# A change to a kernel

A Trainium2 kernel in raw Bass. Each change is traced through the code before it is run; then its result is given, and at the end why.

## The inputs

From the reference program:

~~~python
D_MODEL = 1024
BATCH = 1
SEQ = 1024
DEPTH = 2
DEC_BATCH = 1
DEC_SEQ = 32
PAST_LEN = 512
CHUNK = 64
Q_BLOCK = 128
D_HEAD = 64
H_A = (D_MODEL // 2) // D_HEAD
B_WIDTH = D_MODEL // 2
G_B = 4
B_CHUNK = 128
H_C = (D_MODEL // 2) // D_HEAD
KV_C = max(1, H_C // 4)
H_IDX = 4
D_IDX = 64
TOPK_MAX = 256
D_D = D_MODEL // 2
CONV_W = 3
D_FF = 4 * D_MODEL
N_EVEN = (DEPTH + 1) // 2
N_ODD = DEPTH // 2
EPS = 1e-6
NEG = -1e30
EVEN_SPLITS = (H_A * D_HEAD, H_A * D_HEAD, H_A * D_HEAD, B_WIDTH, B_WIDTH)
ODD_SPLITS = (H_C * D_HEAD, KV_C * D_HEAD, KV_C * D_HEAD, H_IDX * D_IDX, D_IDX, H_IDX, D_D, D_D, D_D)
EVEN_IN = sum(EVEN_SPLITS)
ODD_IN = sum(ODD_SPLITS)
MIX_OUT = H_A * D_HEAD + B_WIDTH
kernel_name = 'hybrid_streaming_encoder_step'
_drawn_inputs = setup_inputs
def setup_inputs(seed: int = 0) -> dict:
    key = jax.random.key(seed)
    ks = iter(jax.random.split(key, 32))
    def nrm(shape, scale=1.0):
        return jax.random.normal(next(ks), shape, jnp.float32) * scale
    def gain(shape):
        return 1.0 + 0.05 * nrm(shape)
    return {
        'x_prompt': nrm((BATCH, SEQ, D_MODEL)),
        'x_sample': nrm((DEC_BATCH, DEC_SEQ, D_MODEL)),
        'cache_a_k': nrm((N_EVEN, DEC_BATCH, PAST_LEN, H_A, D_HEAD)),
        'cache_a_v': nrm((N_EVEN, DEC_BATCH, PAST_LEN, H_A, D_HEAD)),
        'cache_c_k': nrm((N_ODD, DEC_BATCH, PAST_LEN, KV_C, D_HEAD)),
        'cache_c_v': nrm((N_ODD, DEC_BATCH, PAST_LEN, KV_C, D_HEAD)),
        'cache_c_kidx': nrm((N_ODD, DEC_BATCH, PAST_LEN, D_IDX)),
        'state_d_conv': nrm((N_ODD, DEC_BATCH, CONV_W - 1, D_D)),
        'norm_mix_g': gain((DEPTH, D_MODEL)),
        'norm_ffn_g': gain((DEPTH, D_MODEL)),
        'w_in_even': nrm((N_EVEN, D_MODEL, EVEN_IN), D_MODEL ** -0.5),
        'gq_a': gain((N_EVEN, D_HEAD)),
        'gk_a': gain((N_EVEN, D_HEAD)),
        'g_b': gain((N_EVEN, B_WIDTH)),
        'ws_b': nrm((N_EVEN, G_B, B_CHUNK, B_CHUNK), B_CHUNK ** -0.5),
        'bs_b': gain((N_EVEN, G_B, B_CHUNK)),
        'w_out_even': nrm((N_EVEN, MIX_OUT, D_MODEL), MIX_OUT ** -0.5),
        'w_in_odd': nrm((N_ODD, D_MODEL, ODD_IN), D_MODEL ** -0.5),
        'gq_c': gain((N_ODD, D_HEAD)),
        'gk_c': gain((N_ODD, D_HEAD)),
        'conv_w_d': nrm((N_ODD, CONV_W, D_D), CONV_W ** -0.5),
        'w_out_odd': nrm((N_ODD, MIX_OUT, D_MODEL), MIX_OUT ** -0.5),
        'w_ffn1': nrm((DEPTH, D_MODEL, D_FF), D_MODEL ** -0.5),
        'w_ffn2': nrm((DEPTH, D_FF, D_MODEL), D_FF ** -0.5),
    }
def setup_inputs(seed=0):
    import zlib
    import numpy as np
    out = dict(_drawn_inputs(seed))
    spreads = {}
    factors = {'gq_a': 4.208, 'gq_c': 8.0}
    for name, (base, spread) in spreads.items():
        noise = np.random.default_rng([zlib.crc32(name.encode()), seed]).standard_normal(out[name].shape)
        drawn = base * np.exp(spread * noise) if base else spread * noise
        out[name] = __import__('jax').numpy.asarray(drawn.astype(out[name].dtype))
    for name, factor in factors.items():
        out[name] = (out[name] * factor).astype(out[name].dtype)
    return out
~~~

## The kernel

This version passes the check below. Parts that the changes do not touch are left out, as marked.

~~~python
from contextlib import ExitStack
import concourse.bass as bass
from concourse import mybir
F32 = mybir.dt.float32
F32R = mybir.dt.float32r
BF16 = mybir.dt.bfloat16
I32 = mybir.dt.int32
ALU = mybir.AluOpType
ACT = mybir.ActivationFunctionType
P = 128
D = 1024
KT = D // P
TP, TS = 1024, 32
NT = TP + TS
NTT = 9
NCH, CH = 3, NT // 3
FF = 4096
PAST = 512
PT = PAST // P
HD = 64
NH = 8
EPS = 1e-6
NEG = -1e30
SC_UP = 2.0 ** 24
BIG = 2.0 ** 100
QC = 512
UN = 2048
EQ, EK, EV, EU, EVB = 0, 4, 8, 12, 16
OQ, OK, OV, OKI, OB, OC, OH = 0, 4, 5, 8, 9, 13, 17
NZ = 21
ODD_UNITS = [(896, 196), (768, 128), (0, 256), (256, 256), (512, 256),
             (1604, 256), (1860, 256), (2116, 256), (2372, 256), (1092, 256), (1348, 256)]
U_EIN, U_EOUT, U_F0, U_OIN, U_OOUT, U_F1 = 0, 10, 14, 46, 57, 61
J_N0 = 0
J_EIN = 1
E_UNITS = [0, 2, 4, 7, 9, 11, 13, 16, 22, 25]
E_COLS = [2048, 2304, 1536, 1792, 0, 256, 512, 768, 1024, 1280]
E_SVB, E_SQ, E_RQ, E_SK, E_RK = 6, 15, 18, 24, 27
J_EOUT = J_EIN + 31
J_F0 = J_EOUT + 8
J_OI = J_F0 + 160
J_OIN = J_OI + 3
J_OS = J_OIN + 10
J_OR = J_OIN + 15
J_OOUT = J_OIN + 24
J_F1 = J_OOUT + 8
NCHUNK = FF // 256
TOPK = 256
TOPK_S = (PAST + TS) // 4
SCORE0 = [0, 0, 0] + [sum(P * (b + 1) for b in range(2, n)) for n in range(3, 9)]
SC_S = sum(P * (b + 1) for b in range(2, 8))
def tok(i):
    return i * P, (P if i < 8 else TS)
def build_encoder(nc, dram):
    ctx = ExitStack()
    with ctx:
        base = (nc.sbuf_base + 31) // 32 * 32
        def at(name, offset, shape, dtype=F32):
            return nc.alloc_sbuf_tensor_at(name, shape, dtype, offset=base + offset)
        def sem(name):
            return ctx.enter_context(nc.semaphore(name))
        ZB = NT * 4
        o_z = 0
        o_h = o_z + NZ * ZB
        o_w = o_h + 2 * KT * ZB
        o_e = o_w + 6 * UN * 4
        o_f = o_e + (SC_S + PAST + TS) * 4
        Z = at("Z", o_z, [P, NZ, NT])
        xT = at("xT", o_z, [P, KT, NT])
        hid = at("hid", o_h + 4 * ZB, [P, 2, 2, 2, NT], F32R)
        rbuf = at("rbuf", o_h + 12 * ZB, [P, 2, NT])
        hz = at("hz", o_z + KT * ZB, [P, 6, 2, NT], F32R)
        sqt = at("sqt", o_z + 20 * ZB, [P, NT])
        h = at("h", o_h, [P, KT, 2, NT], F32R)
        stage = at("stage", o_w, [P, 2, UN])
        w_sp = at("w_sp", o_w + 2 * UN * 4, [P, 2, 2, UN], F32R)
# ... lines 77 to 88 left out
        G_MIX, G_FFN, G_QA, G_KA, G_VB, G_QC, G_KC, G_CW = 0, 16, 32, 33, 34, 38, 39, 40
# ... lines 90 to 110 left out
        PS = ctx.enter_context(nc.psum_tensor("PS", [P, 8, 512], F32))
        def psz(j):
            s = 3 * (j % 2)
            return PS[:, s:s + 3, 0:CH]
        def tri3(a):
            return a.rearrange("p (c n) -> p c n", c=NCH)
        spill = nc.dram_tensor("x_spill", [P, KT * NT], F32).ap()
        w_stage = [sem("w_stage0"), sem("w_stage1")]
        w_hi_done = sem("w_hi_done")
        w_split = sem("w_split")
        job_done = sem("job_done")
        set_free = [sem("set_free0"), sem("set_free1")]
# ... lines 123 to 150 left out
            def __init__(self, eng, s):
                self.eng, self.s, self.n, self.loop = eng, s, 0, 0
            def link(self, ins):
                self.mark(ins)
                self.sync()
            def mark(self, ins):
                self.n += 1
                ins.then_inc(self.s, 1)
            def sync(self):
                self.eng.wait_ge(self.s, self.n + self.loop)
            def begin(self, i, per):
                self.loop, self.first, self.per = i * per, self.n, per
            def end(self, times):
                assert self.n == self.first + self.per
                self.n, self.loop = self.first + self.per * times, 0
        def evacuated(eng, j, dj2=0):
            eng.wait_ge(set_free[j % 2], j // 2 + 1 + dj2)
        def out_start(eng, dst, src, **kw):
            eng.dma_start(dst, src, **kw).then_inc(out_dma, 16)
            outs[0] += 1
        def tile_ready(eng, blk, k):
            eng.wait_ge(h_ready, 8 * blk + k + 1)
        def gemm_tile(pe, j, slot, nk, wcol, wstep, m, rhs, dj2=0, blk=None, between=None, at_k=5, ks=range(KT)):
            if j >= 2:
                pe.wait_ge(set_free[j % 2], j // 2 + dj2)
            out = psz(j)
            for i, k in enumerate(ks[:nk]):
                if between is not None and i == at_k:
                    between()
                if blk is not None:
                    tile_ready(pe, blk, i)
                for n, (a, b) in enumerate(((0, 0), (0, 1), (1, 0))):
                    lhs = w_sp[:, slot, a, k * wstep + wcol:k * wstep + wcol + m]
                    for c in range(NCH):
                        mm = pe.matmul(out[0:m, c, :], lhs, rhs(k, b)[:, c * CH:(c + 1) * CH],
                                       start=(i == 0 and n == 0), stop=(i == nk - 1 and n == 2))
            mm.then_inc(job_done, 1)
        def ffn_h(k, b):
            return hz[:, k, b, :] if k < 6 else h[:, k - 6, b, :]
        def gemm_in_unit(pe, u, j, widths=(P, P), du=0, dj2=0, blk=None, rhs=lambda k, b: h[:, k, b, :]):
            pe.wait_ge(w_split, u + 1 + du)
            for t, m in enumerate(widths):
                gemm_tile(pe, j + t, u % 2, KT, t * P, 256, m, rhs, dj2,
                          blk if t == 0 else None)
        def pe_ffn(pe, u0, j0, blkh, c0, times):
            pe.wait_ge(w_split, u0 + 1)
            gemm_tile(pe, j0, u0 % 2, KT, 0, 256, P, ffn_h, blk=blkh)
            pe.wait_ge(ss_add, 7 * times)
            for b in range(2):
# ... lines 200 to 202 left out
            pe.matmul(PS[:, 6, 0:TS], ones[:, :], rstd[:, TP:NT], start=True, stop=True).then_inc(ss_done, 1)
            gemm_tile(pe, j0 + 1, u0 % 2, KT, P, 256, P, ffn_h)
            def chunk(c, first_up=True, du=0, dj2=0, dh=0):
                u, j = u0 + 2 * c + 1, j0 + 2 + 10 * c
                if first_up:
                    gemm_in_unit(pe, u, j, du=du, dj2=dj2, rhs=ffn_h)
                    u, j = u + 1, j + 2
                pe.wait_ge(w_split, u + 1 + du)
                pe.wait_ge(hid_ready, c0 + 2 * c + 2 + dh)
                for m in range(KT):
                    gemm_tile(pe, j + m, u % 2, 2, m * P, D, P, lambda k, b: hid[:, c % 2, k, b, :], dj2)
            with pe.Fori(0, 7) as i:
                for c in range(2):
# ... lines 216 to 223 left out
            def up(c, dj2=0, dt=0):
                j = j0 if c == 0 else j0 + 2 + 10 * (c - 1)
                for t in range(2):
                    n = c0 + 2 * c + t
                    evacuated(act, j + t, dj2)
                    x = rbuf[:, t, :]
                    act.activation(x, x, ACT.Square).then_inc(s_done, 1)
                    act.wait_ge(s_done, n + 1 + dt)
                    act.activation(hid[:, c % 2, t, 0, :], x, ACT.Copy).then_inc(hhi_done, 1)
# ... lines 233 to 237 left out
        def dve_ffn(dve, ch, j0, c0, times, last=True):
            dve.wait_ge(rt_done, 3 * times)
            ch.link(dve.reciprocal(rstd[:, :], rstd[:, :]))
            def low(c, t, dt=0):
                dve.wait_ge(hhi_done, c0 + 2 * c + t + 1 + dt)
                dve.tensor_tensor(hid[:, c % 2, t, 1, :], rbuf[:, t, :], hid[:, c % 2, t, 0, :].bitcast(F32),
                                  ALU.subtract).then_inc(hid_ready, 1)
            def up(c, dj2=0, dj=0, dt=0, last=True):
                j = j0 if c == 0 else j0 + 2 + 10 * (c - 1)
                for t in range(2):
                    dve.wait_ge(job_done, j + t + 1 + dj)
                    dve.scalar_tensor_tensor(tri3(rbuf[:, t, :]), psz(j + t), 0.0, tri3(rstd[:, :]), ALU.max,
                                             ALU.mult).then_inc(set_free[(j + t) % 2], 1)
                    if t == 0 or last:
                        low(c, t, dt)
            def down(c, dj2=0, dj=0, dt=0, low_of=None):
                j = j0 + 2 + 10 * c + (2 if c < 15 else 0)
                for m in range(KT):
                    dve.wait_ge(job_done, j + m + 1 + dj)
                    dve.tensor_tensor(tri3(xT[:, m, :]), psz(j + m), tri3(xT[:, m, :]),
                                      ALU.add).then_inc(set_free[(j + m) % 2], 1)
                    if m == 0 and low_of is not None:
                        low(low_of, 1, dt)
# ... lines 261 to 269 left out
        def x_tile_ready(eng, n, m):
            if n == 0:
                eng.wait_ge(xT_ready, NTT)
            else:
                evacuated(eng, {1: J_EOUT, 2: J_F0 + 152, 3: J_OOUT, 4: J_F1 + 152}[n] + m)
        NBLK = [0, 2, 3, 5]
        GAIN = [G_MIX, G_FFN, G_MIX + 8, G_FFN + 8]
        def act_pre_ffn(act, n):
            for k in range(KT):
                x_tile_ready(act, n, k)
                if k == 0:
# ... lines 281 to 289 left out
        def dve_pre_ffn(dve, n, j0):
            dve.wait_ge(x_back, 16 * (n // 2 + 1))
            for k in range(KT):
                dve.wait_ge(job_done, j0 + k + 1)
                dve.tensor_tensor(tri3(xT[:, k, :]), psz(j0 + k), tri3(xT[:, k, :]),
# ... lines 295 to 307 left out
        def act_x_sums(act):
# ... lines 309 to 316 left out
            act.wait_ge(vmix, 16)
            for k in range(KT):
                act.activation(h[:, k, 0, :], xT[:, k, :], ACT.Copy, scale=gv[:, G_MIX + k:G_MIX + k + 1]).then_inc(hi_done, 1)
                if k == 3:
# ... lines 321 to 325 left out
        def dve_x_lo(dve, ch):
            for k in range(KT):
                dve.wait_ge(hi_done, k + 1)
                dve.scalar_tensor_tensor(h[:, k, 1, :], xT[:, k, :], gv[:, G_MIX + k:G_MIX + k + 1],
                                         h[:, k, 0, :].bitcast(F32), ALU.mult, ALU.subtract).then_inc(h_ready, 1)
                if k == 4:
                    dve_x_diag(dve, ch)
        def dve_x_diag(dve, ch):
            dve.wait_ge(xss_done, NTT + 1)
            ch.link(dve.reciprocal(xss[:, 0, :], xss[:, 1, :]))
            for i in range(NTT):
                dve.tensor_scalar(diag[:, i, :], ident[:, :], xss[:, 0, i:i + 1], None, ALU.mult).then_inc(xd_done, 1)
        def pe_x_spread(pe):
            pe.wait_ge(xd_done, NTT)
            d = diag[:, :, :].rearrange("p i n -> p (i n)")
            for c in range(NCH):
                mm = pe.matmul(psz(J_N0)[:, c, :], ones[:, :], d[:, c * CH:(c + 1) * CH], start=True, stop=True)
            mm.then_inc(job_done, 1)
# ... lines 344 to 346 left out
        def act_n2(act):
            def high(k):
                act.activation(h[:, k, 0, :], xT[:, k, :], ACT.Copy, scale=gv[:, G_MIX + 8 + k:G_MIX + 9 + k]).then_inc(hi_done, 1)
            for k in range(KT):
                if k == 7:
                    act.wait_ge(job_done, J_F0 + 160)
# ... lines 353 to 367 left out
            def add(m):
                j = J_F0 + 152 + m
                dve.wait_ge(job_done, j + 1)
                dve.tensor_tensor(tri3(xT[:, m, :]), psz(j), tri3(xT[:, m, :]), ALU.add).then_inc(set_free[j % 2], 1)
            def low(k):
                dve.wait_ge(hi_done, 25 + N2_KS.index(k))
                dve.scalar_tensor_tensor(h[:, k, 1, :], xT[:, k, :], gv[:, G_MIX + 8 + k:G_MIX + 9 + k],
                                         h[:, k, 0, :].bitcast(F32), ALU.mult, ALU.subtract).then_inc(h_ready, 1)
            def square(k):
                dve.wait_ge(sq_done, 8 + k + 1)
                if k >= 2:
                    dve.wait_ge(n2_sq, k - 1)
                dve.tensor_tensor(rstd[:, :], Z[:, N2_SQ, :] if k == 1 else rstd[:, :], Z[:, N2_SQ + k, :],
                                  ALU.add).then_inc(n2_sq, 1)
# ... lines 382 to 402 left out
        def pe_n2_spread(pe):
            pe.wait_ge(n2_sq, 7)
            for b in range(2):
                pe.matmul(PS[:, 6 + b, :], ones[:, :], rstd[:, 512 * b:512 * b + 512], start=True,
                          stop=True).then_inc(n2_sum, 1)
        def pe_n2_tail(pe):
            pe.wait_ge(n2_root, 1)
            pe.matmul(PS[:, 6, 0:TS], ones[:, :], rstd[:, TP:NT], start=True, stop=True).then_inc(n2_sum, 1)
        def act_mix(act, b, slots, done, count, stored, bytes_):
            act.wait_ge(done, count)
            act.wait_ge(stored, bytes_)
            if b == 4:
                act.wait_ge(y_done, 28)
            for k, s in enumerate(slots):
                act.activation(h[:, k, 0, :], Z[:, s, :], ACT.Copy).then_inc(hi_done, 1)
            act.wait_ge(h_ready, 8 * b + 8)
            act.dma_start(xT[:, :, :].rearrange("p k n -> p (k n)"), spill).then_inc(x_back, 16)
        def dve_mix(dve, b, slots):
            for k, s in enumerate(slots):
                dve.wait_ge(hi_done, 8 * b + k + 1)
                dve.tensor_tensor(h[:, k, 1, :], Z[:, s, :], h[:, k, 0, :].bitcast(F32),
                                  ALU.subtract).then_inc(h_ready, 1)
        def pe_outproj(pe, u0, j0, b):
            for s in range(4):
                gemm_in_unit(pe, u0 + s, j0 + 2 * s, blk=b if s == 0 else None)
# ... lines 428 to 431 left out
        def act_squares(act, s0, sq0, cnt):
            for t in range(cnt):
                act.activation(Z[:, sq0 + t, :], Z[:, s0 + t, :], ACT.Square).then_inc(zsq, 1)
        def act_root(act, r, j, cnt):
            act.wait_ge(job_done, j + 1)
            act.activation(tri3(r[0:32 * cnt, :]), psz(j)[0:32 * cnt], ACT.Sqrt,
                           bias=eps[0:32 * cnt, 0:1]).then_inc(set_free[j % 2], 1)
        def pe_sums(pe, tiles, j, q0):
            pe.wait_ge(set_free[j % 2], j // 2)
            for t, x in enumerate(tiles):
                pe.wait_ge(zsq, q0 + t + 1)
                for c in range(NCH):
                    mm = pe.matmul(psz(j)[32 * t:32 * t + 32, c, :], heads[:, :], x[:, c * CH:(c + 1) * CH],
                                   start=True, stop=True)
            mm.then_inc(job_done, 1)
        def dve_spread4(dve, ch, x):
            ch.link(dve.memset(x[:, :, :], 0.0))
            for t in range(4):
                r = slice(32 * t, 32 * t + 32)
                ins = dve.tensor_copy(x[r, t, :], spread[r, :])
                if t < 3:
                    ch.link(ins)
            ins.then_inc(sp4, 1)
        def pe_spread4(pe, x, r, j, group):
            pe.wait_ge(sp4, max(1, group))
            pe.wait_ge(zr, group + 1)
            for t in range(4):
                pe.wait_ge(set_free[(j + t) % 2], (j + t) // 2)
                for c in range(NCH):
                    mm = pe.matmul(psz(j + t)[:, c, :], x[:, t, :], r[:, c * CH:(c + 1) * CH], start=True, stop=True)
                mm.then_inc(job_done, 1)
        def dve_recip(dve, r, j, cnt):
            evacuated(dve, j)
            dve.reciprocal(r[0:32 * cnt, :], r[0:32 * cnt, :]).then_inc(zr, 1)
        def dve_scale(dve, s0, g, j, cnt):
            for t in range(cnt):
                dve.wait_ge(job_done, j + t + 1)
                dve.scalar_tensor_tensor(tri3(Z[:, s0 + t, :]), tri3(Z[:, s0 + t, :]), gv[:, g:g + 1], psz(j + t),
                                         ALU.mult, ALU.mult).then_inc(set_free[(j + t) % 2], 1)
# ... lines 471 to 474 left out
        def pe_turn(pe, bank, s, i):
            c0, m = tok(i)
            for t in range(4):
                mm = pe.transpose(PS[0:m, bank, t * P:(t + 1) * P], Z[:, s + t, c0:c0 + m], ident[:, :])
            return mm
        def pe_vb_turns(pe, items):
            pe.wait_ge(zn, 4)
            for i in items:
                if i >= 2:
                    pe.wait_ge(vb_read, i - 1)
                pe_turn(pe, 6 + i % 2, EVB, i).then_inc(vb_turned, 1)
        def pe_v_turns(pe):
            evacuated(pe, J_EIN + 26)
            evacuated(pe, J_EIN + 25)
            for i in range(NTT):
                if i >= 2:
                    pe.wait_ge(v_read, i - 1)
                pe_turn(pe, 6 + i % 2, EV, i).then_inc(v_turned, 1)
        def act_v_turns(act):
            for i in range(NTT):
                _, m = tok(i)
                act.wait_ge(v_turned, i + 1)
                act.activation(vtok[0:m, i, :], PS[0:m, 6 + i % 2, :], ACT.Copy).then_inc(v_read, 1)
        def pe_k_turns(pe):
            evacuated(pe, J_EOUT - 1)
            evacuated(pe, J_EOUT - 2)
            pe.wait_ge(v_read, NTT)
            for n in range(NTT):
                if n >= 8:
                    pe.wait_ge(turn_rd[n % 2], (n - 8) // 2 + 1)
                pe_turn(pe, n % 8, EK, n).then_inc(turned, 1)
        def read_k_turns(eng, par):
            for n in range(par, NTT, 2):
                _, m = tok(n)
                eng.wait_ge(turned, n + 1)
                if par == 0:
                    ins = eng.tensor_copy(ktok[:, n, :] if n < 8 else kts[0:m, :], PS[0:m, n % 8, :])
                else:
                    ins = eng.activation(ktok[0:m, n, :], PS[0:m, n, :], ACT.Copy)
                ins.then_inc(turn_rd[par], 1)
# ... lines 515 to 520 left out
        def pe_ws(pe):
            pe.wait_ge(ws_in, 32)
            pe.wait_ge(vb_read, NTT)
            for g in range(4):
                mm = pe.transpose(PS[:, 6, g * P:(g + 1) * P], wsb[:, g, :], ident[:, :])
            mm.then_inc(ws_t, 1)
            pe.matmul(PS[:, 7, :], ones[0:1, :], bsr[:, :], start=True, stop=True).then_inc(ws_t, 1)
        def pe_spatial(pe, items):
            pe.wait_ge(ws_rd, 3)
            for i in items:
                c0, m = tok(i)
                if i >= 2:
                    pe.wait_ge(sg_rd, 2 * i - 3)
                out = PS[:, 6 + i % 2, :].rearrange("p (g q) -> p g q", g=4)
                for g in range(4):
                    mm = pe.matmul(out[:, g, 0:m], vb_tile(i, m)[:, g * P:(g + 1) * P], wsT[0:m, g, 0:m],
                                   start=True, stop=True)
                mm.then_inc(sg_done, 1)
        def dve_vb_read(dve, items):
            for i in items:
                _, m = tok(i)
                dve.wait_ge(vb_turned, i + 1)
                dve.tensor_copy(vb_tile(i, m), PS[0:m, 6 + i % 2, :]).then_inc(vb_read, 1)
        def dve_ws(dve):
            dve.wait_ge(ws_t, 1)
            dve.tensor_copy(wsT[:, :, :], PS[:, 6, :].rearrange("p (g q) -> p g q", g=4)).then_inc(ws_rd, 1)
            dve.wait_ge(ws_t, 2)
            dve.tensor_copy(wsb[:, :, :], PS[:, 7, :].rearrange("p (g q) -> p g q", g=4)).then_inc(ws_rd, 1)
            dve.wait_ge(ws_rd, 2)
            dve.memset(wsT[64:128, :, 0:64], 0.0).then_inc(ws_rd, 1)
# ... lines 551 to 563 left out
        def pe_even_proj(pe):
            def unit(n, *between):
                pe.wait_ge(w_split, U_EIN + n + 1)
                for t in range(2):
                    gemm_tile(pe, J_EIN + E_UNITS[n] + t, n % 2, KT, t * P, 256, P, lambda k, b: h[:, k, b, :],
                              blk=0 if n == t == 0 else None, between=(lambda: pe_x_spread(pe)) if n == t == 0 else None)
                    if between:
                        between[t]()
# ... lines 572 to 594 left out
            def gelu(n0, s):
                for t in range(2):
                    evacuated(act, J_EIN + n0 + t)
                    act.activation(Z[:, s + t, :], Z[:, s + t, :], ACT.Gelu_apprx_tanh).then_inc(g_done, 1)
# ... lines 599 to 620 left out
            def out(j, s):
                j += J_EIN
                dve.wait_ge(job_done, j + 1)
                dve.tensor_tensor(tri3(Z[:, s, :]), psz(j), tri3(rstd[:, :]), ALU.mult)\
                   .then_inc(set_free[j % 2], 1)
# ... lines 626 to 659 left out
        STEPS = [(0, [0, 1, 2, 3], 0, P), (1, [0, 1], 0, 2 * P), (1, [2, 3], 0, 2 * P)]
        STEPS += [(b_, [p_], 0, (b_ + 1) * P) for b_ in (2, 3) for p_ in range(4)]
        ONE = len(STEPS)
# ... lines 663 to 666 left out
        NS = len(STEPS)
        ORDER = [0, 1, 2, 3, 8, 4, 5, 6, 7]
# ... lines 669 to 672 left out
        def zps(s):
            return PS[:, 2 * (s % 2):2 * (s % 2) + 2, :]
        def newest(s):
            return s < ONE or (s - ONE) % 2 == 0
        def columns(s):
            b, ps, k0, w = STEPS[s]
            return w if b == 8 else len(ps) * w
        def kept_at(s):
            n = columns(s)
            if s < ONE:
                return kept[s % 2], (QC if s // 2 % 2 == 0 else 2 * QC + 2) - n
            end = 2 * QC + 2 - (0 if newest(s) else columns(s - 1))
            return kept[(ONE + (s - ONE) // 2) % 2], end - n
        def kept_free(s):
            x, c0 = kept_at(s)
            for t in range(s - 1 if newest(s) else s - 2, -1, -1):
                y, d0 = kept_at(t)
                if y is x and d0 < c0 + columns(s) and c0 <= d0 + columns(t):
                    return t + 1
            return 0
        SCANS = [sum(2 * columns(x) // STEPS[x][3] for x in range(s + 1)) for s in range(NS)]
# ... lines 694 to 718 left out
        def pe_z(pe, s):
# ... lines 720 to 726 left out
            if newest(s):
                for e in range(2):
                    for n in range(len(ps)):
                        mm = pe.matmul(z[:, e, (n + 1) * w - P:(n + 1) * w], dneg_r[:, :], ident_r[:, :],
                                       start=False, stop=True, skip_group_check=True)
# ... lines 732 to 751 left out
        def pe_w_turns(pe, s, e):
            n = columns(s)
            pe.wait_ge(a_w, s + 1)
            if s >= 1:
                pe.wait_ge(a_pt[e], s)
            for c in range(0, n, P):
                m = min(P, n - c)
                mm = pe.transpose(PS[0:m, 4 + e, c:c + P], sg[s % 5][:, e, c:c + m], ident[:, :])
            mm.then_inc(a_tn[e], 1)
# ... lines 761 to 783 left out
        def w_out(eng, s, e):
            m, n = (TS, P) if columns(s) < P else (P, columns(s))
            eng.wait_ge(a_tn[e], s + 1)
            if s >= 2:
                eng.wait_ge(a_pv, s - 1)
            return wT[e][0:m, s % 2, 0:n], PS[0:m, 4 + e, 0:n]
# ... lines 790 to 817 left out
                        dve.wait_ge(a_sc, SCANS[it - 1])
                    for e in range(2):
                        dve.wait_ge(a_st, 2 * it + e + 1)
                        for c in range(0, columns(it), w):
                            at_e = x[:, e, c0 + c:c0 + c + w]
                            dve.tensor_tensor_scan(at_e[:, ::-1], zps(it)[:, e, c:c + w][:, ::-1],
                                                   ones[:, 0:1].to_broadcast([P, w]),
                                                   1.0 if newest(it) else x[:, e, c0 + w:c0 + w + 1],
                                                   ALU.mult, ALU.mult).then_inc(a_sc, 1)
        def act_stick(act):
            for t in (1, 3):
                act.wait_ge(b_kt, t + 1)
                act.activation(kpT[:, t, :], PS[:, 4 + t, :], ACT.Copy).then_inc(b_kr[1], 1)
            for it in range(NS + 3):
                if it < NS:
                    n = columns(it)
                    z = zps(it)[:, :, 0:n]
                    act.wait_ge(a_z, it + 1)
                    if it >= 5:
                        act.wait_ge(a_tn[1], it - 4)
                    act.activation(sg[it % 5][:, :, 0:n], z, ACT.Sigmoid).then_inc(a_sg, 1)
                    act.wait_ge(a_sg, it + 1)
                    for e in range(2):
                        act.activation(z[:, e, :], z[:, e, :], ACT.Sigmoid, scale=-1.0).then_inc(a_st, 1)
                if 0 <= it - 3 < NS:
                    dst, src = w_out(act, it - 3, 0)
                    act.activation(dst, src, ACT.Copy).then_inc(a_pt[0], 1)
        def pool_stick(pool):
            for s in range(NS):
                n = columns(s)
                x, c0 = kept_at(s)
                w = sg[s % 5][:, :, 0:n]
                pool.wait_ge(a_sc, SCANS[s])
                pool.tensor_tensor(w, w, x[:, :, c0 + 1:c0 + 1 + n], ALU.mult).then_inc(a_w, 1)
        r2 = lambda name, off, shape, dt=F32: at(name, o_h + off, shape, dt)
        Lb = r2("Lb", 0, [P, 6, D])
        vtc = r2("vtc", 24576, [P, NTT, P])
        ktc = r2("ktc", 29184, [P, NTT, P])
        kpTc = r2("kpTc", 33792, [P, 2, PAST])
        vptc = r2("vptc", 37888, [P, PT, P])
        m01 = r2("m01", 44032, [P, 2, 256])
        sel = Z[:, 6:9, 0:D]
        cinp = r2("cinp", 46080, [P, 4, NT + 4])
        st = r2("st", 63040, [P, 4, 72])
        yc = at("yc", o_z + OC * ZB, [P, NT + 2])
        ytap = at("ytap", o_z + (OC + 2) * ZB, [P, NT + 2])
        zslot = lambda name, s, shape: at(name, o_z + s * ZB, shape)
        qi = zslot("qi", 15, [P, 2, NT])
        kiD = zslot("kiD", 13, [P, NT])
        kipt = zslot("kipt", 14, [P, PT, P])
        kipT = at("kipT", o_z + 14 * ZB + 2112, [P, PAST])
        kitok = zslot("kitok", 17, [P, NTT, HD])
        reach = at("reach", o_z + 6 * ZB, [P, SC_S + PAST + TS], BF16)
        pT = [at(f"pT{i}", o, [P, D]) for i, o in enumerate((o_z + 6 * ZB, o_z + 6 * ZB + 4096,
                                                             o_z + OH * ZB, o_z + OH * ZB + 4096))]
        kS = Z[:, 8, :]
        kip_in, kid_in, kid_cp = sem("kip_in"), sem("kid_in"), sem("kid_cp")
        i_tp, i_rd = sem("i_tp"), sem("i_rd")
        ki_out, out_c = sem("ki_out"), sem("out_c")
        kptc = zslot("kptc", 7, [P, 2, PT, P])
        sel_done = sem("sel_done")
        spread5 = zslot("spread5", 9, [P, 5, P])
        O_SQ = [17, 18, 19, 20, 9]
        r_o = Z[:, 10, :]
        OT = [0, 1, 2, 3, 4, 5, 13, 14, 15, 16, 17, 18, 19, 20, 9, 10, 11, 12]
        OJ = [J_OIN + j for j in (0, 1, 2, 3, 4, 5, 6, 7, 8, 9, 11, 12, 13, 14, 20, 21, 22, 23)]
        cand_set, act_count = sem("cand_set"), sem("act_count")
        c_tp, c_rd = sem("c_tp"), [sem("c_rd_dve"), sem("c_rd_act")]
        ks_in, cp_in, vp_in, cst_in = sem("ks_in"), sem("cp_in"), sem("vp_in"), sem("cst_in")
        cv_done, y_done = sem("cv_done"), sem("y_done")
        cv_tp, cv_rd, out_s = sem("cv_tp"), sem("cv_rd"), sem("out_s")
        c_l, c_m, c_e, c_t, c_pv = (sem(x) for x in ("c_logits", "c_max", "c_exp", "c_turned", "c_pv"))
        c_pt = [sem("c_pt_act"), sem("c_pt_dve")]
        c_r, c_n, c_at = sem("c_recip"), sem("c_norm"), sem("c_at")
        NPAIR = 36
        BLOCKS = [0, 1, 2, 3, 8, 4, 5, 6, 7]
        ROWS = [P] * 6 + [TS]
        SC0 = [SCORE0[b] for b in range(2, 8)] + [SC_S]
        SCN = [P * (b + 1) for b in range(2, 8)] + [PAST + TS]
        ACT_BLOCKS, DVE_BLOCKS = (5, 4, 3), (2, 1, 6, 0)
        def banks(b, n, m):
            return PS[0:m, b:b + 2, :].rearrange("p b n -> p (b n)")[:, 0:n]
        def act_z_evac(act, j0, s0, n, func):
            Zf = Z[:, :, :].rearrange("p s n -> p (s n)")
            with act.Fori(0, n // 2) as i:
                for t in range(2):
                    act.wait_ge(job_done, j0 + t + 1 + i * 2)
                    dst = Zf[:, bass.ds(i * (2 * NT) + (s0 + t) * NT, NT)]
                    act.activation(tri3(dst), psz(j0 + t), func).then_inc(set_free[(j0 + t) % 2], 1)
        def pe_odd_sums(pe):
            pe.wait_ge(set_free[J_OS % 2], J_OS // 2)
            pe.wait_ge(n2_done, 3)
            for c in range(NCH):
                pe.matmul(psz(J_OS)[:, c, :], ones[0:1, :], Z[0:1, s_epsv, c * CH:(c + 1) * CH], start=True, stop=False)
            for t in range(5):
                pe.wait_ge(zsq, 13 + t)
                g = 32 * (t % 4)
                for c in range(NCH):
                    mm = pe.matmul(psz(J_OS)[g:g + 32, c, :], (heads5 if t == 4 else heads)[:, :],
                                   Z[:, O_SQ[t], c * CH:(c + 1) * CH], start=False, stop=(t > 0))
            mm.then_inc(job_done, 1)
        def pe_odd_spread(pe):
            pe.wait_ge(sp4, 2)
            pe.wait_ge(zr, 3)
            for t in range(5):
                j = J_OR + t
                pe.wait_ge(set_free[j % 2], j // 2)
                for c in range(NCH):
                    mm = pe.matmul(psz(j)[:, c, :], spread5[:, t, :], r_o[:, c * CH:(c + 1) * CH], start=True, stop=True)
                mm.then_inc(job_done, 1)
        UNITS = [(bi, t, c, min(512, SCN[bi] - c)) for bi in range(7) for t in range(2) for c in range(0, SCN[bi], 512)]
        GEMM_AT = [1, 4, 7, 10, 13, 16, 19, 21, 23]
        s_mm, s_relu, s_acc = sem("s_logits"), sem("s_relu"), sem("s_acc")
        oi_mm, oi_rd = sem("oi_chunk"), sem("oi_chunk_read")
        def s_banks(n, m, w):
            b0 = 2 * (n % 3)
            return PS[0:m, b0:b0 + 2, 0:w]
        def pe_scores(pe):
            pe.wait_ge(w_split, U_OIN + 3)
            for n, (bi, t, c, w) in enumerate(UNITS):
                if n >= 3:
                    pe.wait_ge(s_acc, 2 * n - 4)
                m = ROWS[bi]
                for e in range(2):
                    r = slice(64 * e, 64 * e + 64)
                    q = qi[r, t, (bi + 2) * P:(bi + 3) * P] if bi < 6 else qi[r, t, TP:NT]
                    if bi < 6:
                        keys = kiD[r, c:c + w]
                    else:
                        keys = kipT[r, :] if c == 0 else kiD[r, TP:NT]
                    mm = pe.matmul(s_banks(n, m, w)[:, e, :], q, keys, start=True, stop=True)
                mm.then_inc(s_mm, 1)
                if n in GEMM_AT:
                    pe_oi_part(pe, GEMM_AT.index(n))
        def pe_oi_part(pe, g):
            c, part = g // 3, g % 3
            if c == 2 and part == 0:
                pe.wait_ge(oi_rd, 1)
            terms = [(k, n, a, b) for k in range(KT) for n, (a, b) in enumerate(((0, 0), (0, 1), (1, 0)))]
            for k, n, a, b in terms[8 * part:8 * part + 8]:
                mm = pe.matmul(PS[:, 6 + c % 2, 0:CH], w_sp[:, U_OIN % 2, a, k * 256:k * 256 + P],
                               h[:, k, b, c * CH:(c + 1) * CH], start=(k == n == 0), stop=(k == KT - 1 and n == 2))
            if part == 2:
                mm.then_inc(oi_mm if c < 2 else job_done, 1)
        def pe_odd(pe):
            hh = lambda k, b: h[:, k, b, :]
            pe.wait_ge(w_split, U_OIN + 1)
            gemm_tile(pe, J_OI, U_OIN % 2, KT, P, 256, 68, hh, blk=3, ks=N2_KS)
            pe_n2_spread(pe)
            gemm_tile(pe, J_OI + 1, U_OIN % 2, KT, 0, 256, P, hh, between=lambda: pe_n2_tail(pe), at_k=2)
            evacuated(pe, J_OI)
            for i in range(NTT):
                c0, m = tok(i)
                mm = pe.transpose(PS[0:m, 7 - i // 7, (i % 7) * 68:(i % 7 + 1) * 68], Z[0:68, OKI, c0:c0 + m],
                                  ident[0:68, 0:68])
            mm.then_inc(i_tp, 1)
            def kip_turns():
                pe.wait_ge(kip_in, 32)
                pe.wait_ge(i_rd, 6)
                for i in range(PT):
                    mm = pe.transpose(PS[:, 6, i * P:(i + 1) * P], kipt[:, i, :], ident[:, :])
                mm.then_inc(i_tp, 1)
            pe.wait_ge(w_split, U_OIN + 2)
            gemm_tile(pe, J_OI + 2, (U_OIN + 1) % 2, KT, 0, 256, P, hh, between=kip_turns)
            evacuated(pe, J_OI + 1)
            evacuated(pe, J_OI + 2)
            pe.wait_ge(kid_in, 16)
            pe.wait_ge(kid_cp, 1)
            pe.wait_ge(i_rd, 7)
            pe_scores(pe)
            pe.wait_ge(s_acc, 2 * len(UNITS))
            gemm_tile(pe, J_OIN + 1, U_OIN % 2, KT, P, 256, P, hh)
            for s in range(1, 5):
                gemm_in_unit(pe, U_OIN + 2 + s, J_OIN + 2 * s)
            pe_odd_sums(pe)
            gemm_in_unit(pe, U_OIN + 7, J_OIN + 11)
            gemm_in_unit(pe, U_OIN + 8, J_OIN + 13)
            pe_odd_spread(pe)
            gemm_in_unit(pe, U_OIN + 9, J_OIN + 20)
            gemm_in_unit(pe, U_OIN + 10, J_OIN + 22)
            evacuated(pe, J_OOUT - 1)
            evacuated(pe, J_OOUT - 2)
            for n in range(6):
                s, b0 = (OV, 4) if n < 3 else (OK, -3)
                for t in range(3):
                    i = (n % 3) * 3 + t
                    c0, m = tok(i)
                    mm = pe.transpose(PS[0:m, b0 + n, t * P:(t + 1) * P], Z[:, s, c0:c0 + m], ident[:, :])
                if n == 2:
                    pe.wait_ge(cst_in, 16)
                    for j in range(2):
                        mm = pe.transpose(PS[:, 6, 3 * P + 4 * j:3 * P + 4 * j + 4], crow[0:4, j, :], ident[0:4, 0:4])
                mm.then_inc(c_tp, 1)
            pe.wait_ge(cp_in, 64)
            for n in range(2):
                for i in range(PT):
                    mm = pe.transpose(PS[:, 7 - 4 * n, i * P:(i + 1) * P], kptc[:, n, i, :], ident[:, :])
                mm.then_inc(c_tp, 1)
            pe.wait_ge(c_rd[0], 5)
            pe.wait_ge(c_rd[1], 6)
            pe.wait_ge(ks_in, 32)
            for it in range(NPAIR + 3):
                if it == 8:
                    pe.wait_ge(cv_done, 6)
                    for n, c in enumerate((NT + 2, TP)):
                        for j in range(2):
                            mm = pe.transpose(PS[0:4, 1, (2 * n + j) * P:(2 * n + j + 1) * P], cinp[:, :, c + j], ident[:, :])
                        mm.then_inc(cv_tp, 1)
                if it < NPAIR:
                    b, p = BLOCKS[it // 4], it % 4
                    g = p // 2
                    c0, m = tok(b)
                    if it >= 1:
                        pe.wait_ge(c_m, 2 * it)
                    if b < 8:
                        for c in range(0, (b + 1) * P, 512):
                            w = min(512, (b + 1) * P - c)
                            for e in range(2):
                                keys = Z[:, OK, :] if g == e else kS
                                r = slice(64 * e, 64 * e + 64)
                                mm = pe.matmul(PS[:, 2 * e + c // 512, 0:w], Z[r, OQ + p, c0:c0 + P], keys[r, c:c + w],
                                               start=True, stop=True)
                                if c + w == (b + 1) * P:
                                    mm.then_inc(c_l, 1)
                    else:
                        for e in range(2):
                            r = slice(64 * e, 64 * e + 64)
                            pe.matmul(PS[0:TS, 2 * e, :], Z[r, OQ + p, TP:NT], kpTc[r, 0 if g == e else 1, :],
                                      start=True, stop=True)
                        for e in range(2):
                            keys = Z[:, OK, :] if g == e else kS
                            r = slice(64 * e, 64 * e + 64)
                            pe.matmul(PS[0:TS, 2 * e + 1, 0:TS], Z[r, OQ + p, TP:NT], keys[r, TP:NT],
                                      start=True, stop=True).then_inc(c_l, 1)
                if 0 <= it - 2 < NPAIR:
                    pe_p_turns(pe, 2 * (it - 2))
                if 0 <= it - 3 < NPAIR:
                    pe_pv(pe, it - 3)
                if 0 <= it - 2 < NPAIR:
                    pe_p_turns(pe, 2 * (it - 2) + 1)
            pe.wait_ge(c_at, 9)
            pe_outproj(pe, U_OOUT, J_OOUT, 4)
        def pe_p_turns(pe, t):
            b, e = BLOCKS[t // 8], t % 2
            pe.wait_ge(c_n, t + 1)
            if t >= 1:
                pe.wait_ge(c_pt[1 - e], (t - 1) // 2 + 1)
            if b < 8:
                for kt in range(b + 1):
                    mm = pe.transpose(PS[:, 4 + kt // 4, (kt % 4) * P:(kt % 4 + 1) * P],
                                      Lb[:, t % 6, kt * P:(kt + 1) * P], ident[:, :])
            else:
                for kt in range(5):
                    w = P if kt < 4 else TS
                    mm = pe.transpose(PS[0:w, 4, kt * TS:(kt + 1) * TS],
                                      Lb[0:TS, t % 6, kt * P:kt * P + w], ident[0:TS, 0:TS])
            mm.then_inc(c_t, 1)
        def pe_pv(pe, i):
            q, b, p = i // 4, BLOCKS[i // 4], i % 4
            g = p // 2
            for e in range(2):
                pe.wait_ge(c_pt[e], i + 1)
            if p == 0 and q >= 2:
                pe.wait_ge(c_at, q - 1)
            if p == 0 and b == 8:
                pe.wait_ge(vp_in, 16)
            n, m = (b + 1, P) if b < 8 else (5, TS)
            for kt in range(n):
                for e in range(2):
                    w = pT[(2 * i + e) % 4]
                    if b < 8:
                        w, v = w[:, kt * P:(kt + 1) * P], vtc[:, kt, g * HD:(g + 1) * HD]
                    elif kt < 4:
                        w, v = w[:, kt * TS:(kt + 1) * TS], vptc[:, kt, g * HD:(g + 1) * HD]
                    else:
                        w, v = w[0:TS, kt * TS:(kt + 1) * TS], vtc[0:TS, 8, g * HD:(g + 1) * HD]
                    mm = pe.matmul(PS[64 * e:64 * e + 64, 6 + q % 2, p * P:p * P + m], v, w,
                                   start=(kt == 0), stop=(kt == n - 1))
            mm.then_inc(c_pv, 1)
        def act_odd(act, ch):
            evacuated(act, J_OI)
            act.activation(kiD[0:64, :], Z[0:64, OKI, :], ACT.Copy).then_inc(kid_cp, 1)
            def oi_chunk(c):
                dst = Z[:, OT[0], c * CH:(c + 1) * CH]
                if c < 2:
                    act.wait_ge(oi_mm, c + 1)
                    act.activation(dst, PS[:, 6 + c, 0:CH], ACT.Copy).then_inc(oi_rd, 1)
                else:
                    act.wait_ge(job_done, J_OIN + 1)
                    act.activation(dst, PS[:, 6, 0:CH], ACT.Copy).then_inc(set_free[J_OIN % 2], 1)
            for n, (bi, t, c, w) in enumerate(UNITS):
                act.wait_ge(s_mm, n + 1)
                x = s_banks(n, ROWS[bi], w)
# ... lines 1111 to 1113 left out
            oi_chunk(2)
            act.wait_ge(s_acc, 2 * len(UNITS))
            act.wait_ge(ki_out, 32)
            def count(n):
                act.wait_ge(cand_set, n + 1)
                for bi in ACT_BLOCKS:
                    r = slice(SC0[bi], SC0[bi] + SCN[bi])
                    act.activation(reach[:, r], score[:, r], ACT.Sign, scale=-1.0, bias=bs_[:, n % 2, bi:bi + 1],
                                   accum_out=bs_[:, 2, bi:bi + 1]).then_inc(act_count, 1)
# ... lines 1123 to 1166 left out
        def pt_out(eng, t):
            b, e = BLOCKS[t // 8], t % 2
            x = pT[t % 4]
            eng.wait_ge(c_t, t + 1)
            if t >= 4:
                eng.wait_ge(c_pv, t // 2 - 1)
            pieces = ((x[:, 0:(b + 1) * P], banks(4, (b + 1) * P, P)),) if b < 8 else \
                     ((x[0:TS, P:P + TS], PS[0:TS, 4, P:P + TS]), (x[:, 0:P], PS[:, 4, 0:P]))
            for dst, src in pieces:
                ins = eng.activation(dst, src, ACT.Copy) if e == 0 else eng.tensor_copy(dst, src)
            ins.then_inc(c_pt[e], 1)
        def dve_odd(dve, ch):
            def out(j, dst, r, m=P):
                dve.wait_ge(job_done, j + 1)
                dve.tensor_tensor(tri3(dst), psz(j)[0:m], tri3(Z[0:m, r, :]), ALU.mult).then_inc(set_free[j % 2], 1)
# ... lines 1182 to 1193 left out
            dve.wait_ge(i_rd, 7)
            for n, (bi, t, c, w) in enumerate(UNITS):
                m = ROWS[bi]
                tile = bi + 2 if bi < 6 else 8
                s = score[0:m, SC0[bi] + c:SC0[bi] + c + w]
                dve.wait_ge(s_relu, n + 1)
                for e in range(2):
                    x, hh = s_banks(n, m, w)[:, e, :], 2 * t + e
                    v = wi[0:m, tile, hh:hh + 1]
                    if hh == 0:
                        dve.tensor_scalar(s, x, v, None, ALU.mult).then_inc(s_acc, 1)
                    else:
                        dve.wait_ge(s_acc, 2 * n + e)
                        dve.scalar_tensor_tensor(s, x, v, s, ALU.mult, ALU.add).then_inc(s_acc, 1)
                if t == 1 and c + w == SCN[bi] and bi < 6:
                    dve.wait_ge(s_acc, 2 * n + 2)
                    ch.link(dve.memset(score[0:64, SC0[bi] + SCN[bi] - 64:SC0[bi] + SCN[bi]], NEG))
            CNT, KV, KEPT, THR, UP, LOW = range(2, 8)
# ... lines 1212 to 1215 left out
            up_ = lambda r: state[:, r, 0:7].bitcast(I32)
            dve.wait_ge(s_acc, 2 * len(UNITS))
            dve.wait_ge(oi_rd, 2)
            ch.mark(dve.memset(f(CNT), 0.0))
# ... lines 1220 to 1291 left out
            LE = CNT
# ... lines 1293 to 1409 left out
        def sp_odd(sp_, weights):
            w = cols(dram["w_in_odd"][0])
            def unit(n):
                c, width = ODD_UNITS[n]
                weights(U_OIN + n, w[:, :, c:c + width], width)
            unit(0)
            unit(1)
# ... lines 1417 to 1462 left out
        rows = lambda w: w.rearrange("(r p) n -> p r n", p=P)
        stage_in = [stage[:, s, :].rearrange("p (k n) -> p k n", k=KT) for s in range(2)]
        stage_dn = [stage[:, s, :].rearrange("p (k n) -> p k n", k=2) for s in range(2)]
        CONSTS = 3
        @block.sync
        def _(sp_):
# ... lines 1469 to 1484 left out
            def weights(u, src, width=256, du=0):
                s = u % 2
                if u >= 2:
                    sp_.wait_ge(w_split, u - 1 + du)
                dst = stage_in[s][:, :, 0:width] if src.shape[1] == KT else stage_dn[s]
                sp_.dma_start(dst, src).then_inc(w_stage[s], 16)
            def gate_weights():
                sp_.dma_start(wsb[:, :, :], dram["ws_b"][0].rearrange("g p q -> p g q")).then_inc(ws_in, 16)
                sp_.dma_start(bsr[:, :], dram["bs_b"].rearrange("a g p -> a (g p)")).then_inc(ws_in, 16)
            def ffn_units(u0, w1, w2):
                weights(u0, w1[:, :, 0:256])
                with sp_.Fori(0, NCHUNK - 1) as c:
                    weights(u0 + 1, w1[:, :, bass.ds(c * 256 + 256, 256)], du=c * 2)
                    weights(u0 + 2, w2[:, bass.ds(c * 2, 2), :], du=c * 2)
                weights(u0 + 31, w2[:, 30:32, :])
# ... lines 1500 to 1535 left out
        def _(pool):
# ... lines 1537 to 1545 left out
            def last_job(u):
                if u < U_EOUT:
                    return J_EIN + E_UNITS[u] + 1
                for u0, j0, n in ((U_EOUT, J_EOUT, 4), (U_OOUT, J_OOUT, 4)):
                    if u0 <= u < u0 + n:
                        return j0 + 2 * (u - u0) + 1
                if U_OIN <= u < U_OOUT:
                    n = u - U_OIN
                    return J_OI + 2 * n + (1 if n in (0, 7, 8) else 6 if n > 8 else 0)
                u0, j0 = (U_F0, J_F0) if u < U_OIN else (U_F1, J_F1)
                n = u - u0
                if n == 0:
# ... lines 1558 to 1561 left out
            def split(u, du=0, ds=0, dj=0):
# ... lines 1563 to 1569 left out
                for q in range(0, UN, 512):
                    pool.wait_ge(w_hi_done, 4 * u + q // 512 + 1 + 4 * du)
                    lo = pool.tensor_tensor(w_sp[:, s, 1, q:q + 512], stage[:, s, q:q + 512],
                                            w_sp[:, s, 0, q:q + 512].bitcast(F32), ALU.subtract)
                lo.then_inc(w_split, 1)
            def split_ffn(u0):
                for n in range(3):
                    split(u0 + n)
                with pool.Fori(0, NCHUNK - 2) as i:
                    for n in (3, 4):
                        split(u0 + n, du=i * 2, ds=i * 16, dj=i * 10)
                split(u0 + 31)
# ... lines 1582 to 1588 left out
            split_ffn(U_F0)
            split(U_OIN)
            pool.wait_ge(n2_sq, 7)
            split(U_OIN + 1)
            for u in range(U_OIN + 2, U_OOUT + 1):
                split(u)
            pool_odd(pool)
# ... lines 1596 to 1662 left out
        def _(pe):
            pe.wait_ge(consts, CONSTS)
            for i in range(NTT):
                c0, m = tok(i)
                pe.wait_ge(x_in[i], 16)
                if i >= 4:
                    pe.wait_ge(xT_ready, i - 3)
                for k in range(KT):
                    mm = pe.transpose(PS[:, 2 * (i % 4) + k // 4, (k % 4) * P:(k % 4) * P + m],
                                      xtok[0:m, i, k * P:(k + 1) * P], ident[0:m, 0:m])
# ... lines 1673 to 1682 left out
            pe_ffn(pe, U_F1, J_F1, 5, 32, 2)
            for m in range(KT):
                x_tile_ready(pe, 4, m)
            for i in range(NTT):
                c0, m = tok(i)
                if i >= 4:
                    pe.wait_ge(y_rd[i % 2], (i - 4) // 2 + 1)
                for k in range(KT):
                    mm = pe.transpose(PS[0:m, 2 * (i % 4) + k // 4, (k % 4) * P:(k % 4 + 1) * P],
                                      xT[:, k, c0:c0 + m], ident[:, :])
                mm.then_inc(y_tp, 1)
_INS = ["x_prompt", "x_sample", "cache_a_k", "cache_a_v", "cache_c_k", "cache_c_v", "cache_c_kidx", "state_d_conv",
        "norm_mix_g", "norm_ffn_g", "w_in_even", "gq_a", "gk_a", "g_b", "ws_b", "bs_b", "w_out_even",
        "w_in_odd", "gq_c", "gk_c", "conv_w_d", "w_out_odd", "w_ffn1", "w_ffn2"]
_OUTS = [("y_prompt", (1, TP, D)), ("y_sample", (1, TS, D)),
# ... lines 1698 to 1705 left out
def kernel(**inputs):
# ... lines 1707 to 1712 left out
    for name in _INS:
        a = _np.ascontiguousarray(inputs[name])
        arrays[f"in_{name}"] = a
        dram[name] = nc.dram_tensor(f"in_{name}", a.shape, _mybir.dt.from_np(a.dtype), kind="ExternalInput").ap()
    for name, shape in _OUTS:
        dram[name] = nc.dram_tensor(f"out_{name}", shape, _mybir.dt.float32, kind="ExternalOutput").ap()
# ... lines 1719 to 1722 left out
~~~

## The check

Each version is built for the chip and then run in the instruction-level simulator with its race detector on. The run must end, and the outputs must be finite and agree with the reference within bounds. A version can fail by a data race, a semaphore race, a deadlock, NaN or inf, wrong values, a read of memory that it has not written, or a refusal by the build. The simulator fills memory that was never written with NaN and refuses most reads of bytes that still belong to an earlier tile.

## Change 1, to the kernel above

~~~diff
--- before.py
+++ after.py
@@ -930,10 +930,9 @@
         s_mm, s_relu, s_acc = sem("s_logits"), sem("s_relu"), sem("s_acc")
         oi_mm, oi_rd = sem("oi_chunk"), sem("oi_chunk_read")
         def s_banks(n, m, w):
-            b0 = 2 * (n % 3)
+            b0 = 4 - 2 * (n % 3)
             return PS[0:m, b0:b0 + 2, 0:w]
         def pe_scores(pe):
-            pe.wait_ge(w_split, U_OIN + 3)
             for n, (bi, t, c, w) in enumerate(UNITS):
                 if n >= 3:
                     pe.wait_ge(s_acc, 2 * n - 4)
@@ -950,6 +949,8 @@
                 if n in GEMM_AT:
                     pe_oi_part(pe, GEMM_AT.index(n))
         def pe_oi_part(pe, g):
+            if g == 0:
+                pe.wait_ge(w_split, U_OIN + 3)
             c, part = g // 3, g % 3
             if c == 2 and part == 0:
                 pe.wait_ge(oi_rd, 1)
@@ -985,7 +986,7 @@
             pe.wait_ge(kid_cp, 1)
             pe.wait_ge(i_rd, 7)
             pe_scores(pe)
-            pe.wait_ge(s_acc, 2 * len(UNITS))
+            pe.wait_ge(s_acc, 2 * len(UNITS) - 2)
             gemm_tile(pe, J_OIN + 1, U_OIN % 2, KT, P, 256, P, hh)
             for s in range(1, 5):
                 gemm_in_unit(pe, U_OIN + 2 + s, J_OIN + 2 * s)
~~~

### Trace

1. The hunks in order.
 - `s_banks`: `b0` goes from `2 * (n % 3)` to `4 - 2 * (n % 3)`. It picks PSUM banks for score units, used by PE, ACT (`x = s_banks(...)`) and DVE.
 - `pe_scores`: loses `pe.wait_ge(w_split, U_OIN + 3)` at its top.
 - `pe_oi_part`: gains that same wait when `g == 0`.
 - `pe_odd`: the wait after `pe_scores` drops from `2 * len(UNITS)` to `2 * len(UNITS) - 2` on `s_acc`.

2. Constants. `SCN` is 384, 512, 640, 768, 896, 1024, 544, giving 1, 1, 2, 2, 2, 2, 2 chunks. Twice those is 24 units, n = 0..23. Job numbers: `J_EOUT` = 32, `J_F0` = 40, `J_OI` = 200, `J_OIN` = 203. `psz(j)` is banks 0-2 for even j and banks 3-5 for odd j.

3. New bank map. n%3 = 0 gives banks 4-5, 1 gives 2-3, 2 gives 0-1. Unit 0 takes 4-5, unit 1 takes 2-3, unit 2 takes 0-1; unit 12 takes 4-5; units 21, 22, 23 take 4-5, 2-3, 0-1. All three engines call one function, so they agree on the banks.

4. Does unit 0 now enter banks 4-5 too early? Their last user is job 201 (`J_OI + 1`, banks 3-5). `evacuated(pe, J_OI + 1)` and `evacuated(pe, J_OI + 2)` stand before `pe_scores`, so banks 0-5 are all drained. Banks 6 and 7 lie outside this map. Entry is sound.

5. Reuse inside the loop. Unit 3 waits `s_acc` >= 2, which is both accumulates of unit 0, its predecessor in banks 4-5. Unit 12 waits 20, covering units 0..9. Unit 23 waits 42, covering units 0..20, and unit 20 was the last in banks 0-1. The mirrored map keeps a period of three, and these waits still match it.

6. Moved wait on `w_split`. Units 0 and 1 read `qi`, `kiD` and `kipT`, none of them `w_sp`. What orders those? `evacuated` for jobs 201 and 202, `kid_in` 16, `kid_cp` 1 and `i_rd` 7 all precede the scores. The first `w_sp` read of this phase is `pe_oi_part(pe, 0)`, after unit 1 (`GEMM_AT[0]` = 1), and the wait comes before its first matmul. Later parts g = 1..8 run on the same queue behind it.

7. Could that position deadlock? Printed `last_job` gives job 201 for n = 0, so splitting unit 48 into slot 0 depends on job 201, finished earlier. Parts of `split` are left out, but the printed dependency does not need any score unit. The PE merely waits later than before, so no cycle appears in the printed lines.

8. The loosened wait. `s_acc` rises by two per unit: after unit 22 it is 46, and unit 23 supplies 47 and 48. The new wait is 46, so PE can pass with neither accumulate of unit 23 done. The next instruction group is `gemm_tile(pe, J_OIN + 1, ...)`, job 204, even, banks 0-2. Unit 23 lies in banks 0-1 under the new map, rows 0:32, columns 0:32 (bi = 6, t = 1, c = 512, w = 32).

9. Does something else close this? `gemm_tile` waits `set_free[0]` >= 102. Even jobs 0, 2, ..., 202 are 102 evacuations, so the wait is met by job 202, drained before `pe_scores`. `pe_oi_part(pe, 8)` sits between unit 23 and the gemm, but for g = 8, c = 2 and part = 2, it holds no wait. No `between` or `blk` is passed. So nothing makes PE wait for ACT or DVE on unit 23.

10. The consumers. DVE waits `s_relu` 24, then reads `s_banks(23, ...)[:, 0, :]` in bank 0 and `[:, 1, :]` in bank 1. Job 204's first matmul (k = 0, `start=True`) writes all 128 rows and 352 columns of bank 0, then bank 1. The bytes overlap. The Trainium skill's PSUM page also says that a TensorE write and another engine's access to one bank and quadrant at the same time collide. The eight matmuls of part 8 only make time pass; they establish no order.

11. Later jobs: 205 writes banks 3-5, where units 21 (4-5) and 22 (2-3) ended by `s_acc` 46, and it waits for job 203 through `set_free[1]` >= 102. No second conflict there. Some ACT lines between `x = s_banks` and `oi_chunk(2)` are left out; the DVE reads alone decide step 10.

12. Forecast. The moved split wait and the bank mirror hold inside the score loop. The combination of mirror and shortened final wait leaves job 204's writes to banks 0-1 unordered against DVE's reads of unit 23. A race detector should report that before any value is compared, whatever the actual timing.

Verdict before the run: it fails with a data race (chance of passing: 3 in 100).

### Result

The version failed with a data race.

~~~text
PsumBankConflict: PSUM bank conflict (core 0): PE WRITE(PS) and the earlier DVE READ(PS) both use PSUM bank 0, partitions 0-31, and nothing orders them: the earlier instruction is DVE instruction #589 and engine PE is only synchronized with DVE instructions through #588.
Prior Instruction I-3561 : DVE TensorScalarPtr wait:S[s_acc]>=46 out=[dt.float32@score_96_set+4736:[[4768, 32], [1, 32]]] in=[dt.float32@PS_set:[[4096, 32], [1, 32]], dt.float32@wi_65_set+34:[[36, 32], [1, 1]], dt.float32@score_96_set+4736:[[4768, 32], [1, 32]]] op0=AluOpType.mult reverse0=False op1=AluOpType.add reverse1=False apply_transpose=False is_tensor_scalar_addr=False is_scalar_tensor_tensor=True is_tensor_tensor_scan=False negate_second_output=False  update:S[s_acc]++1
Current Instruction I-10115 :  PE Matmult wait:S[set_free0]>=102 out=[dt.float32@PS_set:[[4096, 128], [1, 352]]] in=[dt.float32r@h_55_set:[[16896, 128], [1, 352]], dt.float32r@w_sp_57_set+128:[[8192, 128], [1, 128]]] start_tensor_calc=True stop_tensor_calc=False tile_size=(128, 128) tile_position=(0, 0) 
~~~

## Trying a fix

Step 10 found it: the prior line's `s_acc` >= 46 and 32 columns are unit 23, e = 0, in bank 0; the current line's `set_free0` >= 102 and 352 columns open job 204. Only `s_acc` 48 covers both DVE reads, so `pe_odd` must wait for that.

~~~diff
--- before.py
+++ after.py
@@ -987,5 +987,5 @@
             pe.wait_ge(i_rd, 7)
             pe_scores(pe)
-            pe.wait_ge(s_acc, 2 * len(UNITS) - 2)
+            pe.wait_ge(s_acc, 2 * len(UNITS))
             gemm_tile(pe, J_OIN + 1, U_OIN % 2, KT, P, 256, P, hh)
             for s in range(1, 5):
~~~

With 24 units, `s_acc` reaches 48 only after DVE has read banks 0 and 1 for unit 23, and ACT precedes DVE there through `s_relu`. Job 204 then enters drained banks, and job 205 follows it. No new cycle appears: those accumulates need only scores already issued and the parts of job 203 issued between them. The mirrored banks and the moved `w_split` wait stay; the small remaining risk is a later fault in omitted lines that the first error hid. Chance of passing: 95 in 100.

The patched version passed the check.

The pass confirms that the full `s_acc` count closes the reported conflict and that the check finds no later fault behind it; the patched version was not run on a chip. The patch cures the fault. It gives up job 204's overlap with unit 23's accumulates and keeps the bank mirror and the moved `w_split` wait. The forecast's "need only scores already issued" leans on left-out ACT lines.

## Why change 1 failed

The deciding rule comes from the message and from the Trainium skill's PSUM page: accesses by two engines to one bank and quadrant need an order between them. Before the change, the full `s_acc` wait ahead of job 204 gave that order.

On a chip. By that page a chip could be harmed too, through a collision and wrong reads, and the bytes themselves overlap. Whether the timing would hit it is not run.

The trace in hindsight. The trace's forecast was right, and steps 8 to 10 decided it. The message confirms the `set_free[0]` >= 102 computed in step 9. One detail of step 6 is false: units 0 and 1 have `bi` = 0 and read only `qi` and `kiD`, while `kipT` is read only for `bi` = 6; the step's conclusion that neither unit reads `w_sp` stands. Step 10 gives one first matmul to banks 0 and 1; in the `c` loop the first matmul writes bank 0 and the second writes bank 1, and the overlap stands. Step 7 rests partly on left-out lines of `split` and says so. The patched version keeps the moved `w_split` wait inside `pe_oi_part` and the mirrored banks, so its pass in the simulator closes the doubt of step 7 and bears out steps 4 and 5 and the conclusion of step 6.

To carry over. When a wait before PSUM reuse is loosened by some increments, compute which banks and quadrants the accesses behind those increments use under the bank map in force. Compare them with every later job that is issued before another wait covers those accesses, not only with the next one.
